# A change to a kernel

A Trainium2 kernel in raw Bass. Each change is traced through the code before it is run; then its result is given, and at the end why.

## The inputs

From the reference program:

~~~python
D_MODEL = 1024
BATCH = 1
SEQ = 1024
DEPTH = 2
N_A_LAYERS = DEPTH // 2
N_B_LAYERS = DEPTH - N_A_LAYERS
RET_HEADS = 4
RET_QK_DIM = D_MODEL // RET_HEADS
RET_V_DIM = 2 * D_MODEL // RET_HEADS
RET_CHUNK = 128
ROPE_BASE = 10000.0
SWA_HEADS = 16
SWA_KV_HEADS = 4
SWA_GROUP = SWA_HEADS // SWA_KV_HEADS
SWA_HEAD_DIM = 64
WINDOW = 128
BLOCK = WINDOW
REL_BUCKETS = 32
REL_MAX_DIST = 128
D_FF = 2816
CONV_WIDTH = 3
NORM_EPS = 1e-6
kernel_name = "yoco_retention_swa_sink_hybrid"
_drawn_inputs = setup_inputs
def setup_inputs(seed: int = 0) -> dict:
    key = jax.random.key(seed)
    ks = jax.random.split(key, 24)
    D, F = D_MODEL, D_FF
    nrm = lambda k, shape, s: jax.random.normal(k, shape, jnp.float32) * s
    ret_in_cols = 2 * RET_HEADS * RET_QK_DIM + 2 * RET_HEADS * RET_V_DIM
    return {
        "x": nrm(ks[0], (BATCH, SEQ, D), 1.0),
        "c": nrm(ks[1], (BATCH, D), 1.0),
        "norm_g": 1.0 + nrm(ks[2], (DEPTH, 4, D), 0.05),
        "ada_w": nrm(ks[3], (DEPTH, D, 6 * D), 0.1 * D ** -0.5),
        "ada_b": nrm(ks[4], (DEPTH, 6 * D), 0.01),
        "ret_w_in": nrm(ks[5], (N_A_LAYERS, D, ret_in_cols), D ** -0.5),
        "ret_w_out": nrm(ks[6], (N_A_LAYERS, RET_HEADS * RET_V_DIM, D), (RET_HEADS * RET_V_DIM) ** -0.5),
        "kv_norm_g": 1.0 + nrm(ks[7], (D,), 0.05),
        "kv_ada_w": nrm(ks[8], (D, 2 * D), 0.1 * D ** -0.5),
        "kv_ada_b": nrm(ks[9], (2 * D,), 0.01),
        "kv_w": nrm(ks[10], (D, 2 * SWA_KV_HEADS * SWA_HEAD_DIM), D ** -0.5),
        "swa_w_q": nrm(ks[11], (N_B_LAYERS, D, SWA_HEADS * SWA_HEAD_DIM), D ** -0.5),
        "swa_w_o": nrm(ks[12], (N_B_LAYERS, SWA_HEADS * SWA_HEAD_DIM, D), (SWA_HEADS * SWA_HEAD_DIM) ** -0.5),
        "swa_sinks": nrm(ks[13], (N_B_LAYERS, SWA_HEADS), 0.5),
        "rel_bias": nrm(ks[14], (REL_BUCKETS, SWA_HEADS), 0.5),
        "ffn_w_up": nrm(ks[15], (DEPTH, D, 2 * F), D ** -0.5),
        "ffn_conv_w": nrm(ks[16], (DEPTH, CONV_WIDTH, 2 * F), CONV_WIDTH ** -0.5),
        "ffn_conv_b": nrm(ks[17], (DEPTH, 2 * F), 0.01),
        "ffn_w_down": nrm(ks[18], (DEPTH, F, D), F ** -0.5),
    }
def setup_inputs(seed=0):
    import zlib
    import numpy as np
    out = dict(_drawn_inputs(seed))
    spreads = {}
    factors = {'swa_sinks': 8.0, 'ffn_conv_b': 4.106}
    for name, (base, spread) in spreads.items():
        noise = np.random.default_rng([zlib.crc32(name.encode()), seed]).standard_normal(out[name].shape)
        drawn = base * np.exp(spread * noise) if base else spread * noise
        out[name] = __import__('jax').numpy.asarray(drawn.astype(out[name].dtype))
    for name, factor in factors.items():
        out[name] = (out[name] * factor).astype(out[name].dtype)
    return out
~~~

## The kernel

This version passes the check below. Parts that the changes do not touch are left out, as marked.

~~~python
import math
from contextlib import ExitStack
import numpy as np
import concourse.bass as bass
from concourse import mybir
F32 = mybir.dt.float32
F32R = mybir.dt.float32r
ACT = mybir.ActivationFunctionType
ALU = mybir.AluOpType
AX = mybir.AxisListType
P = 128
D = 1024
S = 1024
KT = D // P
TT = S // P
HALF = 512
RH = 4
DK = D // RH
DV = 2 * D // RH
CH = 128
NC = S // CH
# ... lines 22 to 27 left out
FT = FF // P
# ... lines 29 to 31 left out
NVEC = 14
M_SH_M0, M_SC_M0, M_GT_M0, M_SH_F0, M_SC_F0, M_GT_F0, M_SH_KV, M_SC_KV = range(8)
M_SH_M1, M_SC_M1, M_GT_M1, M_SH_F1, M_SC_F1, M_GT_F1 = range(8, 14)
RET_SLOTS = 16
RET_UPS = 12
RET_ENTRIES = RET_SLOTS + 3 * KT
FFN_SLOTS = 6 * NG
KV_SLOTS = 4
SWA_SLOTS = 4
N_FFN0 = RET_SLOTS * RH
N_KV = N_FFN0 + FFN_SLOTS
N_SWA = N_KV + KV_SLOTS
N_FFN1 = N_SWA + SWA_SLOTS * KVH
N_SLOTS = N_FFN1 + FFN_SLOTS
U_FFN0 = RET_UPS * RH
U_KV = U_FFN0 + 4 * NG
U_SWA = U_KV + KV_SLOTS
U_FFN1 = U_SWA + 2 * KVH
ADA_UNITS = {0: 4, 1: 4, 3: 4, 4: 4, 6: 8}
RET_LOCAL = [j + sum(n for a, n in ADA_UNITS.items() if a < j) for j in range(RET_SLOTS)]
RET_FIRST = 3
D_FFN0 = 4 * RH
D_SWA = D_FFN0 + 2 * NG
D_FFN1 = D_SWA + 2 * KVH
# ... lines 56 to 63 stand in the diff
C_CB = C_CW + 2 * 3 * 2 * FT
N_COLS = C_CB + 2 * 2 * FT
T_XI = 0
T_GINV = T_XI + RH * CH
T_ZETA = T_GINV + RH
T_GC = T_ZETA + RH
T_TRI = T_GC + RH
T_ID = T_TRI + CH
T_ONES = T_ID + P
# ... lines 73 to 79 stand in the diff
    ctx = ExitStack()
    with ctx:
        offset = [nc.sbuf_base + (-nc.sbuf_base) % 32]
        def put(name, cols, dt=F32, at=None):
            where = offset[0] if at is None else at
            t = nc.alloc_sbuf_tensor_at(name, [P, cols], dt, offset=where)
            if at is None:
                offset[0] += 4 * cols + (-4 * cols) % 32
            return t, where
# ... lines 89 to 91 left out
        first = put("first", N_FIRST * 1024, at=h_at)[0].ap().rearrange("p (e c) -> p e c", e=N_FIRST)
        y_acc = put("y_acc", TT * D)[0].ap().rearrange("p (t d) -> p t d", t=TT)
# ... lines 94 to 96 left out
        qk = put("qk", 4 * S, at=g_at)[0].ap().rearrange("p (f s) -> p f s", f=4)
        turned = put("turned", 2 * 1024, at=g_at + 4 * 2 * S)[0].ap().rearrange("p (r c) -> p r c", r=2)
        raw = put("raw", 2 * 1024)[0].ap().rearrange("p (r c) -> p r c", r=2)
        W_hi = put("W_hi", 2 * 1024, F32R)[0].ap().rearrange("p (r c) -> p r c", r=2)
        W_lo = put("W_lo", 2 * 1024, F32R)[0].ap().rearrange("p (r c) -> p r c", r=2)
        scr = put("scratch", 4 * 1024)[0].ap().rearrange("p (f s) -> p f s", f=4)
        state = put("state", 2 * 1024)[0].ap().rearrange("p (r c) -> p r c", r=2)
# ... lines 104 to 109 stand in the diff
        ms = put("ms", 2 * TT)[0].ap()
        rs = put("rs", 2 * TT)[0].ap()
        small = put("small", 64)[0].ap()
# ... lines 113 to 119 stand in the diff
        on = put("on", 2 * DV)[0].ap().rearrange("p (r c) -> p r c", r=2)
        assert offset[0] <= nc.sbuf_usable_end, offset[0]
        offset[0] = shared_at
        qT = put("qT", 2 * S)[0].ap().rearrange("p (f s) -> p f s", f=2)
        kd = state[:, 0, :]
        vtok = put("vtok", NB * KVH * HD)[0].ap().rearrange("p (b c) -> p b c", b=NB)
# ... lines 126 to 135 left out
        ones = tab[:, T_ONES:T_ONES + P]
# ... lines 137 to 142 left out
        def bank(b, n=1):
            return ps[:, 512 * b:512 * (b + n)]
        def sem(name):
            return ctx.enter_context(nc.semaphore(name))
        landed = [sem("landed0"), sem("landed1")]
        first_in = [sem(f"first_in{i}") for i in range(4)]
        first_sum = sem("first_sum")
        used = sem("used")
        w_hi = sem("w_hi")
        slot_done = sem("slot_done")
        u_free = sem("u_free")
        d_ready, d_free = sem("d_ready"), sem("d_free")
        consts, tabs_in, apart = sem("consts"), sem("tabs_in"), sem("apart")
# ... lines 156 to 162 stand in the diff
        b_diag, b_row, b_gate = sem("b_diag"), sem("b_row"), sem("b_gate")
        b_sq, b_ms, b_rs, b_y, b_x, b_xn = (sem(n) for n in ("b_sq", "b_ms", "b_rs", "b_y", "b_x", "b_xn"))
        t_ready, h_tmp, h_hi, h_lo = sem("t_ready"), sem("h_tmp"), sem("h_hi"), sem("h_lo")
        rot_add = sem("rot_add")
        a_kt, a_vt, a_kv, a_s, a_m = (sem(n) for n in ("a_kt", "a_vt", "a_kv", "a_s", "a_m"))
        a_r, a_R, a_o, a_mv, a_ve, a_rs = (sem(n) for n in ("a_r", "a_R", "a_o", "a_mv", "a_ve", "a_rs"))
        a_on, a_ot, a_oe = (sem(n) for n in ("a_on", "a_ot", "a_oe"))
        g_sg, g_mul, g_hi, g_lo = (sem(n) for n in ("g_sg", "g_mul", "g_hi", "g_lo"))
        c_init = sem("c_init")
        kv_out, kv_vt, kv_vtok = sem("kv_out"), sem("kv_vt"), sem("kv_vtok")
        kd_in, bias_in, vg_in, ns_in = (sem(n) for n in ("kd_in", "bias_in", "vg_in", "ns_in"))
        r_set, r_in, r_mm, r_row, r_out = (sem(n) for n in ("r_set", "r_in", "r_mm", "r_row", "r_out"))
        s_qk, s_add, s_mx, s_ex = (sem(n) for n in ("s_qk", "s_add", "s_mx", "s_ex"))
        s_rd, s_p, s_pt, s_pa, s_pb = (sem(n) for n in ("s_rd", "s_p", "s_pt", "s_pa", "s_pb"))
        s_pv, s_oh, s_ol = (sem(n) for n in ("s_pv", "s_oh", "s_ol"))
        stream = stream_d.rearrange("e p c -> p e c")
# ... lines 179 to 182 left out
        def norm_at(layer, i):
            return C_NORM + (layer * 4 + i) * KT
        BOUNDARIES = [
# ... lines 186 to 200 left out
        def piece_landed(base, per, i, local):
            r = (base + local) % 2
            return r, 8 * per * i + 16 * ((base + local - r) // 2 + 1)
        LAST_TILES = [(0, 0), (1, 0), (0, 1), (1, 1)] + [(t, half) for t in range(2, TT) for half in range(2)]
        TILES_WITH = [1 + LAST_TILES.index((t, 1)) for t in range(TT)]
        modded = state.rearrange("p r (q c) -> p (r q) c", q=2)
        block = ctx.enter_context(nc.Block())
# ... lines 208 to 219 stand in the diff
                    sp.wait_ge(used, 2 * i + (r - 1))
                    sp.dma_start(raw[:, r:r + 1, :], stream[:, bass.ds(2 * i + r, 1), :]).then_inc(landed[r], 16)
        @block.tensor
        def _(pe):
            def weights(w, parts):
# ... lines 225 to 233 left out
            def up_ready(piece, u):
                pe.wait_ge(used, piece + 1)
# ... lines 236 to 242 left out
            def down_slot(piece, dslot, w, f0):
                pe.wait_ge(used, piece + 1)
                wh, wl = weights(w, 2)
                for t in range(TT):
# ... lines 247 to 249 left out
                    for f in range(2):
                        nc.tensor.matmul(o, G_hi[:, f0 + f, tok], wh[:, f, :], start=(f == 0), stop=False)
# ... lines 252 to 265 stand in the diff
                    pe.wait_ge(b_xn, xn_base + 4 * (half + 1))
                if turn_counts(number) + i >= 2:
                    pe.wait_ge(h_tmp, turn_counts(number) + i - 1)
                for t in range(4):
                    last = nc.tensor.transpose(bank(6 + k % 2)[:, P * t:P * (t + 1)],
                                               y_acc[:, 4 * half + t, P * k:P * (k + 1)], ident)
# ... lines 272 to 291 left out
            def last_downs(b, piece, dslot, f0, u_before):
                pe.wait_ge(used, piece + 1)
                for idx, (t, half) in enumerate(LAST_TILES):
                    if idx == 2:
                        gate_row(b, u_before)
                        pe.wait_ge(used, piece + 2)
# ... lines 298 to 306 left out
            def gate_row(b, u_before):
                pe.wait_ge(b_diag, b)
                pe.wait_ge(u_free, u_before + 2)
                for half in range(2):
# ... lines 311 to 326 stand in the diff
                if part == "turn":
                    if c > 0:
# ... lines 329 to 362 left out
                if part == "back":
                    pe.wait_ge(a_on, 8 * h + (c + 1))
                    if c > 0:
                        pe.wait_ge(a_oe, 8 * h + c)
                    for f in range(4):
                        last = nc.tensor.transpose(bank(7)[:, P * f:P * (f + 1)],
# ... lines 369 to 386 stand in the diff
                    if c < NC - 1:
                        retention_chunk(h, c + 1, "turn")
                        retention_chunk(h, c + 1, "scores")
                        retention_chunk(h, c, "state")
                    retention_chunk(h, c, "out")
                    if c > 0:
                        retention_chunk(h, c - 1, "back")
                for j in range(6, 10):
# ... lines 395 to 403 stand in the diff
                        down_slot(piece(j), 4 * h + (j - 10), j % 2, 0)
                    pe.wait_ge(g_lo, 4 * h + 4)
                    last_downs(1, piece(12), 4 * h + 2, 2, U_FFN0)
# ... lines 407 to 415 left out
            def ffn(n0, u0, d0, g0, number, b):
                def up_group(n, u, start=0):
                    for j in range(start, 4):
                        up_slot(n + (E_LATER + j), u + j, j)
                def down_group(n, dslot, group, parity):
                    pe.wait_ge(g_lo, g0 + 2 * group + 2)
                    for j in range(2):
                        down_slot(n + (E_LATER + j), dslot + j, j % 2, 2 * parity)
                first_pair(n0 + E_LATER, u0, number, b)
                up_group(n0, u0, start=2)
                with pe.Fori(0, NG // 2) as i:
                    n, u, d = n0 + 4 + 12 * i, u0 + 4 + 8 * i, d0 + 4 * i
                    up_group(n, u)
                    down_group(n + 4, d, 2 * i, 0)
                    up_group(n + 6, u + 4)
                    down_group(n + 10, d + 2, 2 * i + 1, 1)
                pe.wait_ge(g_lo, g0 + FT)
                last_downs(b + 1, n0 + (FFN_SLOTS - 2) + E_LATER, d0 + 2 * NG - 2, 0, u0 + 4 * NG)
# ... lines 434 to 509 left out
            def attention(g, last):
                n0, u0 = SWA_SLOTS * g + (N_SWA + 2), 2 * g + (U_SWA + 2)
                piece = n0 + E_LATER
                pe.wait_ge(u_free, u0 + 2)
# ... lines 514 to 545 left out
        def _(act):
            def split(n, piece, w):
                r, value = piece
                act.wait_ge(landed[r], value)
                act.wait_ge(slot_done, n + 1)
                nc.scalar.activation(W_hi[:, w, :], raw[:, r, :], ACT.Copy).then_inc(w_hi, 1)
            def sum_squares(b, of_x, t):
# ... lines 553 to 573 stand in the diff
                    half, k = i // KT, i % KT
                    act.wait_ge(h_tmp, turn_counts(number) + i + 1)
                    nc.scalar.activation(H_hi[:, k, HALF * half:HALF * (half + 1)], modded[:, i % 4, :],
                                         ACT.Copy).then_inc(h_hi, 1)
            def boundary(b, number, n, piece, d_slots, g_count):
                _, _, _, x_new, norm_g, _, _ = BOUNDARIES[b]
# ... lines 580 to 587 left out
                nc.scalar.activation(gate_sb[:, 0, :], bank(0, 2), ACT.Copy).then_inc(b_gate, 1)
                for i in range(TT + 2):
# ... lines 590 to 595 left out
                    if i >= 2:
                        t = i - 2
                        act.wait_ge(b_x, TT * (b - 1) + t + 1)
                        act.dma_start(x_new[P * t:P * (t + 1), :],
                                      scr[:, t % 4, :]).then_inc(x_out_sem[t % 4], 16)
# ... lines 601 to 606 left out
                    if i == TT and norm_g is not None:
                        turn_hi(number, range(4))
                if norm_g is not None:
                    normalise(b, TT - 1)
                    turn_hi(number, range(4, 2 * KT))
                for i in range(4):
# ... lines 613 to 630 stand in the diff
                n0 = RET_SLOTS * h + 2
                for j in range(12 if last else RET_SLOTS):
                    split(n0 + (j + 1), piece_landed(RET_FIRST, RET_ENTRIES, h, RET_LOCAL[j]), (j + 1) % 2)
                    if 3 <= j <= 6:
                        f = j - 3
                        act.wait_ge(slot_done, n0 + (j + 2))
                        if f == 0:
# ... lines 638 to 644 stand in the diff
                                nc.scalar.activation(k_sb[:, c % 2, :], bank(3)[:, 0:DK], ACT.Copy,
# ... lines 646 to 654 stand in the diff
                        f = j - 7
                        act.wait_ge(slot_done, n0 + (j + 2))
                        if f >= 2:
                            act.wait_ge(g_mul, 4 * h + f - 1)
                        nc.scalar.activation(state[:, f % 2, :], bank(2 * ((j - 1) % 2), 2),
                                             ACT.Silu).then_inc(u_free, 1)
                        act.wait_ge(g_mul, 4 * h + f + 1)
                        nc.scalar.activation(G_hi[:, f, :], scr[:, f, :], ACT.Copy).then_inc(g_hi, 1)
# ... lines 663 to 666 left out
            def ffn(layer, n0, u0, g0):
                def take(val, f, u, done, fp, buf, scratch_free=None):
                    act.wait_ge(slot_done, done)
                    if scratch_free is not None:
                        act.wait_ge(g_lo, scratch_free)
                    wcol = C_CW + (layer * 3 + 2) * 2 * FT + val * FT
                    bcol = C_CB + layer * 2 * FT + val * FT
                    act.sem_inc(apart, 1)
                    nc.scalar.activation(scr[:, 2 * fp + val, :], bank(2 * val, 2), ACT.Identity,
                                         bias=cols[:, bass.ds(f + bcol, 1)],
                                         scale=cols[:, bass.ds(f + wcol, 1)]).then_inc(c_init, 1)
                    if val:
                        act.wait_ge(u_free, u + 2)
                        nc.scalar.activation(scr[:, 2 * fp, :], scr[:, 2 * fp, :], ACT.Silu).then_inc(g_sg, 1)
                        act.wait_ge(g_mul, f + (g0 + 1))
                        nc.scalar.activation(G_hi[:, buf, :], scr[:, 2 * fp + 1, :], ACT.Copy).then_inc(g_hi, 1)
                for j in range(1, 4):
                    split(n0 + j + 1, piece_landed(n0 + E_LATER + 1, 0, 0, j), (j + 1) % 2)
                    take((j - 1) % 2, (j - 1) // 2, u0 + j - 1, n0 + j + 2, (j - 1) // 2, (j - 1) // 2)
                take(1, 1, u0 + 3, n0 + 6, 1, 1)
                with act.Fori(0, NG // 2) as i:
                    n, u = 12 * i + (n0 + 4), 8 * i + (u0 + 4)
                    for j in range(12):
                        split(n + (j + 1), piece_landed(n0 + 4 + E_LATER + 1, 12, i, j), (j + 1) % 2)
                        if j - 1 in BODY_UPS:
                            q = BODY_UPS.index(j - 1)
# ... lines 693 to 702 stand in the diff
                nc.scalar.activation(scr[:, j, :], bank(2 * (j % 2), 2), ACT.Copy).then_inc(u_free, 1)
            def split_later(n):
                split(n, piece_landed(n + E_LATER, 0, 0, 0), n % 2)
# ... lines 706 to 709 left out
            for f in range(2):
                act.dma_start(k_dram[P * f:P * (f + 1), :], scr[:, f, :]).then_inc(kv_out, 16)
            act.wait_ge(r_mm, 1)
            nc.scalar.activation(brow[0:QH, :], bank(4)[0:QH, 0:ML], ACT.Copy).then_inc(r_row, 1)
            act.wait_ge(r_row, 1)
            act.dma_start(bias_dram.rearrange("h (r m) -> h r m", m=ML),
                          brow[0:QH, :].unsqueeze(1).to_broadcast([QH, P, ML])).then_inc(r_out, 16)
# ... lines 717 to 721 left out
            for b in range(NB):
                act.wait_ge(kv_vt, b + 1)
                nc.scalar.activation(vtok[:, b, :], bank(4 + b % 2)[:, 0:2 * P], ACT.Copy).then_inc(kv_vtok, 1)
# ... lines 725 to 727 left out
            def load_keys_and_bias(g):
                for half in range(2):
                    act.dma_start(kd[HD * half:HD * (half + 1), :], k_dram[bass.ds(HD * g, HD), :]).then_inc(kd_in, 16)
                act.dma_start(bias, bias_rows[bass.ds(4 * g, 4), :, :].rearrange("h p c -> p h c")).then_inc(bias_in, 16)
            def take_q(n, i):
                act.wait_ge(slot_done, n + 3)
                nc.scalar.activation(qT[:, i, :], bank(2 * i, 2), ACT.Copy, scale=HD ** -0.5).then_inc(u_free, 1)
# ... lines 735 to 738 left out
            def attention(g, last):
# ... lines 740 to 743 left out
                for s in range(NB + 5):
                    if s < NB:
                        act.wait_ge(s_mx, NB * g + (s + 1))
                        w0 = 0 if s > 0 else BLK
                        for hd in range(4):
                            e = scr[:, s % 4, 256 * hd + w0:256 * hd + 256]
                            nc.scalar.activation(e, e, ACT.Exp, bias=stat[:, s % 4, 1, hd:hd + 1],
                                                 accum_out=stat[:, s % 4, 2, hd:hd + 1])
                        nc.scalar.activation(stat[:, s % 4, 3, :], stat[:, s % 4, 4, :], ACT.Exp).then_inc(s_ex, 1)
                    if 4 <= s < NB + 3:
                        act.wait_ge(s_pt, NB * g + (s - 2))
                        nc.scalar.activation(turned[:, (s - 3) % 2, 0:512], bank(6), ACT.Copy).then_inc(s_pa, 1)
                    if s >= 5:
                        b = s - 5
                        act.wait_ge(s_pv, NB * g + (b + 1))
                        nc.scalar.activation(G_hi[:, 0:2, BLK * b:BLK * (b + 1)],
                                             bank(4 + b % 2)[:, 0:256].rearrange("p (f s) -> p f s", f=2),
                                             ACT.Copy).then_inc(s_oh, 1)
# ... lines 762 to 775 left out
        def _(v):
            links = [0]
            def link(ins):
                links[0] += 1
                ins.then_inc(dve, 1)
                v.wait_ge(dve, links[0])
            def split(n, r, w):
# ... lines 783 to 800 stand in the diff
                                                      cols[:, g_col:g_col + KT], ALU.add, ALU.mult)
            def turn_tmp(number, shift, units):
                for i in units:
# ... lines 804 to 807 left out
                    nc.vector.tensor_scalar(modded[:, i % 4, :], bank(6 + k % 2),
                                            amul[:, k:k + 1], mods[:, KT * shift + k:KT * shift + k + 1],
                                            ALU.mult, ALU.add).then_inc(h_tmp, 1)
            def boundary(b, number, n, dslot):
# ... lines 812 to 817 stand in the diff
                nc.vector.tensor_tensor(gate_sb[:, 1, :].rearrange("p (k f) -> p k f", k=KT),
                                        ident.unsqueeze(1).to_broadcast([P, KT, P]),
                                        gvec.unsqueeze(2).to_broadcast([P, KT, P]), ALU.mult).then_inc(b_diag, 1)
                def add_to_residual(t):
                    v.wait_ge(b_rs, squares_done(b, False, t))
                    nc.vector.scalar_tensor_tensor(y_acc[:, t, :], y_acc[:, t, :], rs[:, t:t + 1],
                                                   gate_sb[:, 0, :], ALU.mult, ALU.mult).then_inc(b_y, 1)
                    v.wait_ge(b_y, TT * (b - 1) + t + 1)
                    v.wait_ge(x_in_sem[t % 4], 16 * (2 * b + t // 4 + 1))
                    nc.vector.tensor_tensor(scr[:, t % 4, :], scr[:, t % 4, :], y_acc[:, t, :],
                                            ALU.add).then_inc(b_x, 1)
                done = 0
                for i in range(TT):
                    for idx in range(done, TILES_WITH[i]):
                        t, half = LAST_TILES[idx]
# ... lines 833 to 837 left out
                        nc.vector.tensor_tensor(y, bank(4 + idx % 2), y, ALU.add).then_inc(d_free, 1)
# ... lines 839 to 850 left out
            def add_tile(t, half, ready, value):
                v.wait_ge(ready, value)
                y = y_acc[:, t, HALF * half:HALF * (half + 1)]
                nc.vector.tensor_tensor(y, bank(4 + t % 2), y, ALU.add).then_inc(d_free, 1)
            def down_step(n, dslot, half, others):
                others = list(others)
                for t in range(TT):
# ... lines 858 to 860 left out
                        add_tile(t, half, slot_done, n + 3)
                    if others:
# ... lines 863 to 886 stand in the diff
                x = bank(2 * part, 2)
                sin_to, cos_to = scr[:, 2 * i + part, :], qk[:, 2 * i + part, :]
                nc.vector.tensor_tensor(cos_to, x, rope[:, 0, :], ALU.mult)
                nc.vector.tensor_tensor(sin_to, x, rope[:, 1, :], ALU.mult).then_inc(u_free, 1)
            split(2, 0, 0)
            v.wait_ge(rope_in, 16)
            rotate(0, 0, 0)
# ... lines 894 to 901 stand in the diff
                    if 10 <= j < 14:
                        down_step(n0 + j, 4 * h + (j - 10), j % 2, [next_split])
                    else:
                        next_split()
                    if j <= 2:
# ... lines 907 to 919 stand in the diff
                                                           tab[:, bass.ds(h + T_GINV, 1)], tri,
                                                           ALU.mult, ALU.mult).then_inc(a_m, 1)
                        masked(0)
                        for c in range(NC):
                            if c < NC - 1:
# ... lines 925 to 929 left out
                                else:
                                    v.wait_ge(a_R, 7 * h + c)
                                    nc.vector.scalar_tensor_tensor(new, state[:, c % 2, :],
                                                                   tab[:, bass.ds(h + T_GC, 1)], bank(0, 2),
                                                                   ALU.mult, ALU.add).then_inc(a_R, 1)
# ... lines 935 to 937 left out
                            v.sem_inc(apart, 1)
                            nc.vector.bn_aggr(mv[:, c % 2, :], bn6).then_inc(a_mv, 1)
                            v.wait_ge(a_rs, 8 * h + (c + 1))
                            nc.vector.tensor_scalar(on[:, c % 2, :], bank(4 + c % 2), mv[:, c % 2, 0:1],
                                                    rv[:, c % 2:c % 2 + 1], ALU.subtract, ALU.mult).then_inc(a_on, 1)
# ... lines 943 to 947 left out
            def ffn(layer, n0, u0, d0, zero):
                c0 = 2 * FT * layer
                def conv(val, f, q, fp):
                    dst, src = scr[:, 2 * fp + val, :], bank(2 * val, 2)
                    col = C_CW + layer * 3 * 2 * FT + val * FT
                    def one_back():
                        v.wait_ge(c_init, q + (c0 + 1))
                        nc.vector.scalar_tensor_tensor(dst[:, 1:], src[:, :S - 1],
                                                       cols[:, bass.ds(f + (col + 2 * FT), 1)], dst[:, 1:],
                                                       ALU.mult, ALU.add).then_inc(conv_mid, 1)
                    def two_back():
                        v.wait_ge(conv_mid, q + (c0 + 1))
                        nc.vector.scalar_tensor_tensor(dst[:, 2:], src[:, :S - 2],
                                                       cols[:, bass.ds(f + col, 1)], dst[:, 2:],
                                                       ALU.mult, ALU.add).then_inc(u_free, 1)
                    return [one_back, two_back]
                def run(steps):
                    for step in steps:
                        step()
                for j in range(1, 4):
                    split(n0 + j + 1, (j + 1) % 2, (j + 1) % 2)
                    run(conv((j - 1) % 2, (j - 1) // 2, j - 1, (j - 1) // 2))
                run(conv(1, 1, 3, 1))
                v.wait_ge(y_zero, zero)
                with v.Fori(0, NG // 2) as i:
                    n = 12 * i + (n0 + 4)
                    for j in range(12):
                        work = [lambda: split(n + (j + 1), (j + 1) % 2, (j + 1) % 2)]
                        if j - 1 in BODY_UPS:
                            q = BODY_UPS.index(j - 1)
                            work += conv(q % 2, 4 * i + (2 + q // 2), 8 * i + (4 + q), (q // 2) % 2)
                        if j in BODY_UPS:
                            run(work)
                        else:
                            dslot = 4 * i + (d0 + (j - 4 if j < 6 else j - 8))
                            down_step(n + j, dslot, j % 2, work)
# ... lines 984 to 1045 left out
        def _(gp):
            def root_mean_squares(b, part):
# ... lines 1048 to 1052 left out
                for of_x, t in {"all": order, "first": order[:-1], "last": order[-1:]}[part]:
                    col, count = t + TT * of_x, squares_done(b, of_x, t)
# ... lines 1055 to 1079 left out
            with gp.Fori(0, RH) as h:
                u0 = RET_UPS * h
# ... lines 1082 to 1098 left out
                for f in range(4):
                    gp.wait_ge(u_free, u0 + (8 + f + 3))
                    gp.tensor_tensor(scr[:, f, :], scr[:, f, :], state[:, f % 2, :], ALU.mult).then_inc(g_mul, 1)
# ... lines 1102 to 1106 left out
            gp.dma_start(nsink, sinks_d.to_broadcast([P, QH])).then_inc(ns_in, 16)
            def ffn(layer, u0, g0):
                def tile(f, u, fp, buf):
                    gp.wait_ge(g_sg, f + (FT * layer + 1))
                    gp.wait_ge(u_free, u + 3)
                    m = scr[:, 2 * fp + 1, :]
                    gp.tensor_tensor(m, m, scr[:, 2 * fp, :], ALU.mult).then_inc(g_mul, 1)
                    gp.wait_ge(g_hi, f + (g0 + 1))
                    gp.tensor_tensor(G_lo[:, buf, :], m, G_hi[:, buf, :].bitcast(F32),
                                     ALU.subtract).then_inc(g_lo, 1)
                for f in range(2):
                    tile(f, u0 + 2 * f + 1, f, f)
                with gp.Fori(0, NG // 2) as i:
                    for q in range(4):
                        tile(4 * i + (2 + q), 8 * i + (u0 + 4 + 2 * q + 1), q % 2, (2 + q) % 4)
# ... lines 1122 to 1125 left out
            with gp.Fori(0, KVH) as g:
                gp.wait_ge(slot_done, SWA_SLOTS * g + (N_SWA + 2))
                gp.tensor_copy(vg, vtok[:, :, bass.ds(HD * g, HD)]).then_inc(vg_in, 1)
                for s in range(NB):
# ... lines 1130 to 1132 left out
                    gp.tensor_tensor(e, e, stat[:, s % 4, 5, :].unsqueeze(2).to_broadcast([P, 4, 256 - w0]),
                                     ALU.mult).then_inc(s_p, 1)
# ... lines 1135 to 1163 left out
def _up(w, f):
    return w[:, f].reshape(KT, P, P).transpose(1, 0, 2).reshape(P, 1024)
# ... lines 1166 to 1172 stand in the diff
    win, wout = a["ret_w_in"][0], a["ret_w_out"][0]
    slots = []
    for h in range(RH + 1):
        if h > 0:
            slots += [_down(wout, 4 * (h - 1) + 2 * g, half) for g in range(2) for half in range(2)]
        if h < RH:
# ... lines 1179 to 1181 left out
    def ffn(layer):
        up, down, made = a["ffn_w_up"][layer], a["ffn_w_down"][layer], []
        def ups(g):
            return [_up(up, slice(P * (f + FT * val), P * (f + FT * val + 1))) for f in (2 * g, 2 * g + 1)
                    for val in range(2)]
        def downs(g):
            return [_down(down, 2 * g, half) for half in range(2)]
        made += ups(0)
        for g in range(1, NG):
            made += ups(g) + downs(g - 1)
        return made + downs(NG - 1)
# ... lines 1193 to 1205 left out
    first, units = units[:N_FIRST], units[N_FIRST:]
    pieces, slots = slots[:RET_FIRST], slots[RET_FIRST:]
    for h in range(RH):
        for j in range(RET_SLOTS if h < RH - 1 else RET_SLOTS - 2):
            pieces.append(slots.pop(0))
            pieces += units[:ADA_UNITS.get(j, 0)]
            units = units[ADA_UNITS.get(j, 0):]
    pieces += slots
# ... lines 1214 to 1220 stand in the diff
    import concourse.bacc as bacc
    from concourse.bass_utils import run_bass_kernel_spmd
    a = {name: np.asarray(value) for name, value in inputs.items()}
# ... lines 1224 to 1230 stand in the diff
    args = [nc.dram_tensor(f"in_{name}", value.shape, mybir.dt.from_np(value.dtype), kind="ExternalInput").ap()
            for name, value in arrays.items()]
    out = nc.dram_tensor("out", (S, D), F32, kind="ExternalOutput").ap()
    trunk(nc, *args, out)
    run = run_bass_kernel_spmd(nc, [{f"in_{name}": value for name, value in arrays.items()}], core_ids=[0])
    return run.results[0]["out"].reshape(1, S, D)
~~~

## The check

Each version is built for the chip and then run in the instruction-level simulator with its race detector on. The run must end, and the outputs must be finite and agree with the reference within bounds. A version can fail by a data race, a semaphore race, a deadlock, NaN or inf, wrong values, a read of memory that it has not written, or a refusal by the build. The simulator fills memory that was never written with NaN and refuses most reads of bytes that still belong to an earlier tile. The race detector takes semaphore waits and drains, with what follows from them, as order. Queue order serves between TensorE's matmuls and transposes, except in the row-tile case below; on another engine it does not order a compute instruction's write after an earlier compute instruction's read, whatever the distance. It also counts as data races, when nothing orders them, two engines on one PSUM bank and 32-partition quadrant, reads included; two matmuls from different row tiles of one tiling mode into one bank and quadrant; and two Pool instructions in which different Q7 cores both read or both write the same 16 partitions, the cores being counted from each operand's start partition. A wait on an engine's compute instruction covers its earlier compute instructions. Most reads of SBUF or PSUM bytes last written under another tensor's name are refused, padding included.

## Change 1, to the kernel above

~~~diff
--- before.py
+++ after.py
@@ -56,8 +56,7 @@
 N_FIRST = 2 * KT
 E_LATER = (NVEC - 2) * KT
 N_ENTRIES = N_SLOTS + E_LATER
-C_C = 0
-C_ADAB = C_C + KT
+C_ADAB = 0
 C_NORM = C_ADAB + NVEC * KT
 C_KVN = C_NORM + 8 * KT
 C_CW = C_KVN + KT
@@ -73,7 +72,7 @@
 N_TAB = T_ONES + P
 BODY_UPS = (0, 1, 2, 3, 6, 7, 8, 9)
 ML = 384
-def trunk(nc, x_in, cols_d, first_d, stream_d, sinks_d, rel_d, rope_d, tab_d, hot_d, out):
+def trunk(nc, x_in, c_d, cols_d, first_d, stream_d, sinks_d, rel_d, rope_d, tab_d, hot_d, out):
     x_mid = [nc.dram_tensor(f"x_mid{i}", (S, D), F32).ap() for i in range(3)]
     k_dram = nc.dram_tensor("k_dram", (2 * P, S), F32).ap()
     bias_dram = nc.dram_tensor("bias_dram", (QH, P * ML), F32).ap()
@@ -104,6 +103,7 @@
         cols = put("cols", N_COLS)[0].ap()
         tab = put("tab", N_TAB)[0].ap()
         mods = put("mods", NVEC * KT)[0].ap()
+        ada_sum = put("ada_sum", KT)[0].ap()
         amul = put("amul", KT)[0].ap()
         gvec = put("gvec", KT)[0].ap()
         ssq = put("ssq", 2 * TT)[0].ap()
@@ -113,7 +113,7 @@
         shared_at = offset[0]
         rope = put("rope", 2 * S)[0].ap().rearrange("p (r s) -> p r s", r=2)
         gate_sb = put("gate", 2 * S, at=shared_at)[0].ap().rearrange("p (r s) -> p r s", r=2)
-        acc = put("acc", 1024)[0].ap()
+        c_row = put("c_row", D)[0].ap()
         v_sb = put("v_sb", 2 * DV)[0].ap().rearrange("p (r c) -> p r c", r=2)
         k_sb = put("k_sb", 2 * DK)[0].ap().rearrange("p (r c) -> p r c", r=2)
         sm = put("sm", 2 * CH)[0].ap().rearrange("p (r c) -> p r c", r=2)
@@ -156,7 +156,7 @@
         rope_in = sem("rope_in")
         dve, rd_link, mx_link = sem("dve"), sem("rd_link"), sem("mx_link")
         a_bn, conv_mid = sem("a_bn"), sem("conv_mid")
-        ada_red, ada_out = sem("ada_red"), sem("ada_out")
+        ada_out = sem("ada_out")
         y_zero = sem("y_zero")
         x_in_sem = [sem(f"x_in{i}") for i in range(4)]
         x_out_sem = [sem(f"x_out{i}") for i in range(4)]
@@ -208,12 +208,14 @@
         @block.sync
         def _(sp):
             for t in range(4):
-                sp.dma_start(scr[:, t, :], x_in[P * t:P * (t + 1), :]).then_inc(x_in_sem[t], 16)
+                sp.dma_start(y_acc[:, t, :], x_in[P * t:P * (t + 1), :]).then_inc(x_in_sem[t], 16)
             for i in range(4):
                 part = slice(N_FIRST // 4 * i, N_FIRST // 4 * (i + 1))
                 sp.dma_start(first[:, part, :], first_units[:, part, :]).then_inc(first_in[i], 16)
             for e in range(2):
                 sp.dma_start(raw[:, e, :], stream[:, e, :]).then_inc(landed[e], 16)
+            for t in range(4, TT):
+                sp.dma_start(y_acc[:, t, :], x_in[P * t:P * (t + 1), :]).then_inc(x_in_sem[t % 4], 16)
             sp.dma_start(rope, rope_d).then_inc(rope_in, 16)
             with sp.Fori(1, N_ENTRIES // 2) as i:
                 for r in range(2):
@@ -252,14 +254,6 @@
                         nc.tensor.matmul(o, G_hi[:, f0 + f, tok], wl[:, f, :], start=False, stop=False)
                         last = nc.tensor.matmul(o, G_lo[:, f0 + f, tok], wh[:, f, :], start=False, stop=(f == 1))
                     last.then_inc(d_ready if t < TT - 1 else slot_done, 1)
-            def ada_reduce(v, piece):
-                pe.wait_ge(used, piece + 1)
-                if not isinstance(v, int) or v > 0:
-                    pe.wait_ge(ada_out, v)
-                for k in range(KT):
-                    last = nc.tensor.matmul(bank(7)[:, k:k + 1], acc[:, P * k:P * (k + 1)], ones[:, 0:1],
-                                            start=True, stop=True)
-                last.then_inc(ada_red, 1)
             def turn(number, i, xn_base):
                 half, k = i // KT, i % KT
                 if k == 0:
@@ -311,16 +305,7 @@
                     last = nc.tensor.matmul(bank(half), ones, gate_sb[:, 1, HALF * half:HALF * (half + 1)],
                                             start=True, stop=True)
                 last.then_inc(b_row, 1)
-            pe.wait_ge(tabs_in, 32)
-            for vec, sums in enumerate((acc, state[:, 1, :])):
-                pe.wait_ge(first_sum, KT * (vec + 1))
-                if vec:
-                    pe.wait_ge(ada_out, vec)
-                for k in range(KT):
-                    last = nc.tensor.matmul(bank(7)[:, k:k + 1], sums[:, P * k:P * (k + 1)], ones[:, 0:1],
-                                            start=True, stop=True)
-                last.then_inc(ada_red, 1)
-            pe.wait_ge(ada_out, 2)
+            pe.wait_ge(tabs_in, 48)
             first_pair(0, 0, 0, 0)
             def retention_chunk(h, c, part):
                 tok = slice(CH * c, CH * (c + 1))
@@ -369,18 +354,14 @@
                                                    on[:, c % 2, P * f:P * (f + 1)], ident)
                     last.then_inc(a_ot, 1)
             def retention_head(h, last):
-                u0, v0 = RET_UPS * h + 2, 3 * h + 2
+                u0 = RET_UPS * h + 2
                 def piece(j):
                     return RET_ENTRIES * h + (RET_FIRST + (RET_LOCAL[j - 1] if j > 0 else -1))
                 for j in range(6):
                     up_slot(piece(j), u0 + j, j)
-                    if j == 2:
-                        ada_reduce(v0, piece(2) + 4)
-                ada_reduce(v0 + 1, piece(5) + 4)
                 pe.wait_ge(u_free, u0 + 8)
                 pe.wait_ge(rot_add, 5 * h + 5)
                 pe.wait_ge(d_free, 4 * TT * h + 2)
-                pe.wait_ge(ada_out, v0 + 2)
                 retention_chunk(h, 0, "turn")
                 retention_chunk(h, 0, "scores")
                 for c in range(NC):
@@ -395,9 +376,6 @@
                     up_slot(piece(j), u0 + j, j)
                     if j == 6:
                         retention_chunk(h, NC - 1, "back")
-                    if j == 7:
-                        pe.wait_ge(a_oe, 8 * h + 8)
-                        ada_reduce(v0 + 2, piece(7) + 8)
                 if last:
                     pe.wait_ge(g_lo, 4 * h + 2)
                     for j in range(10, 12):
@@ -553,21 +531,20 @@
                 count = squares_done(b, of_x, t)
                 if count > 1:
                     act.wait_ge(b_sq, count - 1)
-                src, col = (scr[:, t % 4, :], TT + t) if of_x else (y_acc[:, t, :], t)
+                src, col = (scr[:, t % 4, :] if b > 0 else y_acc[:, t, :], TT + t) if of_x else (y_acc[:, t, :], t)
                 nc.scalar.activation(bank(4 if of_x and t >= 6 else 2, 2), src, ACT.Square,
                                      accum_out=ssq[:, col:col + 1]).then_inc(b_sq, 1)
             def load_x(b, t):
                 act.dma_start(scr[:, t % 4, :],
                               BOUNDARIES[b][2][P * t:P * (t + 1), :]).then_inc(x_in_sem[t % 4], 16)
             def load_next(b, old):
-                if b > 0:
-                    act.wait_ge(x_out_sem[old], 16 * (2 * (b - 1) + 1))
+                act.wait_ge(x_out_sem[old], 16 * (2 * (b - 1) + 1))
                 if BOUNDARIES[b][4] is not None:
                     act.wait_ge(b_xn, TT * b + old + 1)
                 load_x(b, old + 4)
             def normalise(b, t):
                 act.wait_ge(b_rs, squares_done(b, True, t))
-                nc.scalar.activation(y_acc[:, t, :], scr[:, t % 4, :], ACT.Copy,
+                nc.scalar.activation(y_acc[:, t, :], scr[:, t % 4, :] if b > 0 else y_acc[:, t, :], ACT.Copy,
                                      scale=rs[:, TT + t:TT + t + 1]).then_inc(b_xn, 1)
             def turn_hi(number, units):
                 for i in units:
@@ -613,18 +590,16 @@
                     act.wait_ge(x_out_sem[i], 16 * 2 * b)
             act.dma_start(cols, cols_d).then_inc(tabs_in, 16)
             act.dma_start(tab, tab_d).then_inc(tabs_in, 16)
-            act.wait_ge(tabs_in, 32)
-            nc.scalar.activation(small[:, 32:32 + KT], cols[:, C_C:C_C + KT], ACT.Silu).then_inc(consts, 1)
-            for t in range(TT + 1):
-                if t < TT:
-                    act.wait_ge(x_in_sem[t % 4], 16 * (t // 4 + 1))
-                    sum_squares(0, True, t)
-                if t > 0:
-                    normalise(0, t - 1)
-                if 2 <= t < 6:
-                    load_next(0, t - 2)
-            for n in range(2):
-                split(n, piece_landed(n, 0, 0, 0), n)
+            act.dma_start(c_row, c_d.to_broadcast([P, D])).then_inc(tabs_in, 16)
+            act.wait_ge(tabs_in, 48)
+            nc.scalar.activation(c_row, c_row, ACT.Silu).then_inc(consts, 1)
+            for t in range(TT):
+                if t == 4:
+                    for n in range(2):
+                        split(n, piece_landed(n, 0, 0, 0), n)
+                act.wait_ge(x_in_sem[t % 4], 16 * (t // 4 + 1))
+                sum_squares(0, True, t)
+                normalise(0, t)
             turn_hi(0, range(2 * KT))
             split(2, piece_landed(2, 0, 0, 0), 0)
             def retention_head(h, last):
@@ -638,7 +613,7 @@
                             act.wait_ge(rot_add, 5 * h + 5)
                         nc.scalar.activation(scr[:, f, :], bank(2 * ((j - 1) % 2), 2), ACT.Copy).then_inc(u_free, 1)
                     if j == 6:
-                        for c in range(NC + 1):
+                        for c in range(NC + 2):
                             if c < NC:
                                 act.wait_ge(a_kt, 8 * h + c + 1)
                                 act.sem_inc(apart, 1)
@@ -646,9 +621,9 @@
                                                      scale=tab[:, bass.ds(h + T_ZETA, 1)]).then_inc(a_kv, 1)
                                 act.wait_ge(a_vt, 8 * h + c + 1)
                                 nc.scalar.activation(v_sb[:, c % 2, :], bank(6), ACT.Copy).then_inc(a_kv, 1)
-                            if c > 0:
-                                act.wait_ge(a_ot, 8 * h + c)
-                                nc.scalar.activation(scr[:, :, CH * (c - 1):CH * c],
+                            if c > 1:
+                                act.wait_ge(a_ot, 8 * h + (c - 1))
+                                nc.scalar.activation(scr[:, :, CH * (c - 2):CH * (c - 1)],
                                                      bank(7).rearrange("p (f s) -> p f s", f=4),
                                                      ACT.Copy).then_inc(a_oe, 1)
                     if 7 <= j <= 10:
@@ -693,10 +668,10 @@
                             f = 4 * i + (2 + q // 2)
                             take(q % 2, f, u + q, n + (j + 2), (q // 2) % 2, (2 + q // 2) % 4,
                                  f + (g0 - 1) if q % 2 == 0 else None)
+            ffn(0, N_FFN0, U_FFN0, 4 * RH)
             act.wait_ge(r_set, 1)
             act.dma_start(rel[0:32, :], rel_d).then_inc(r_in, 16)
             act.dma_start(hot[0:33, :], hot_d).then_inc(r_in, 16)
-            ffn(0, N_FFN0, U_FFN0, 4 * RH)
             boundary(2, 2, N_KV - 2, N_KV - 2 + E_LATER, D_SWA, 4 * RH + FT)
             def take_kv(j):
                 act.wait_ge(slot_done, N_KV + j + 3)
@@ -783,18 +758,15 @@
                 v.wait_ge(w_hi, n + 1)
                 nc.vector.tensor_tensor(W_lo[:, w, :], raw[:, r, :], W_hi[:, w, :].bitcast(F32),
                                         ALU.subtract).then_inc(used, 1)
-            def ada_unit(k, piece, before):
+            def weighted_sum(weights, out):
+                return nc.vector.scalar_tensor_tensor(weights, weights, 1.0, c_row, ALU.mult, ALU.mult, accum_out=out)
+            def ada_unit(k, piece):
                 r, value = piece
                 v.wait_ge(landed[r], value)
-                c_k = small[:, 32 + k:33 + k]
-                if k == 0:
-                    nc.vector.tensor_scalar(acc, raw[:, r, :], c_k, None, ALU.mult).then_inc(used, 1)
-                else:
-                    v.wait_ge(used, before)
-                    nc.vector.scalar_tensor_tensor(acc, raw[:, r, :], c_k, acc, ALU.mult, ALU.add).then_inc(used, 1)
-            def ada_column(vec):
-                v.wait_ge(ada_red, vec + 1)
-                nc.vector.tensor_tensor(mods[:, bass.ds(KT * vec, KT)], bank(7)[:, 0:KT],
+                weighted_sum(raw[:, r, :], ada_sum[:, k:k + 1]).then_inc(used, 1)
+            def ada_column(vec, piece):
+                v.wait_ge(used, piece + 1)
+                nc.vector.tensor_tensor(mods[:, bass.ds(KT * vec, KT)], ada_sum,
                                         cols[:, bass.ds(KT * vec + C_ADAB, KT)], ALU.add).then_inc(ada_out, 1)
             def gain(dst, scale, g_col):
                 return nc.vector.scalar_tensor_tensor(dst, mods[:, KT * scale:KT * (scale + 1)], 1.0,
@@ -812,6 +784,7 @@
                 norm_y, gate, _, _, norm_g, scale, shift = BOUNDARIES[b]
                 if b != 3:
                     split(n + 1, (n + 1) % 2, 1)
+                v.wait_ge(ada_out, NVEC - 2)
                 if norm_g is not None:
                     link(gain(amul, scale, norm_g))
                 link(gain(gvec, gate, norm_y))
@@ -863,24 +836,15 @@
                         others.pop(0)()
             v.wait_ge(consts, 1)
             for e in range(N_FIRST):
-                vec, k = e // KT, e % KT
                 if e % 4 == 0:
                     v.wait_ge(first_in[e // 4], 16)
-                sums, c_k = (acc, state[:, 1, :])[vec], small[:, 32 + k:33 + k]
-                if k == 0:
-                    nc.vector.tensor_scalar(sums, first[:, e, :], c_k, None, ALU.mult).then_inc(first_sum, 1)
-                else:
-                    v.wait_ge(first_sum, e)
-                    nc.vector.scalar_tensor_tensor(sums, first[:, e, :], c_k, sums, ALU.mult,
-                                                   ALU.add).then_inc(first_sum, 1)
-            for vec in range(2):
-                v.wait_ge(ada_red, vec + 1)
-                link(nc.vector.tensor_tensor(mods[:, KT * vec:KT * (vec + 1)], bank(7)[:, 0:KT],
-                                             cols[:, C_ADAB + KT * vec:C_ADAB + KT * (vec + 1)], ALU.add))
-                v.sem_inc(ada_out, 1)
-            link(gain(amul, M_SC_M0, norm_at(0, 0)))
+                weighted_sum(first[:, e, :], mods[:, e:e + 1]).then_inc(first_sum, 1)
             for n in range(2):
                 split(n, n, n)
+            v.wait_ge(first_sum, N_FIRST)
+            link(nc.vector.tensor_tensor(mods[:, 0:N_FIRST], mods[:, 0:N_FIRST], cols[:, C_ADAB:C_ADAB + N_FIRST],
+                                         ALU.add))
+            link(gain(amul, M_SC_M0, norm_at(0, 0)))
             turn_tmp(0, M_SH_M0, range(2 * KT))
             def rotate(n, i, part):
                 v.wait_ge(slot_done, n + 3)
@@ -894,8 +858,9 @@
             def retention_head(h, last):
                 n0, vec0 = RET_SLOTS * h + 2, 3 * h + 2
                 def next_unit(j, i, k):
-                    at = RET_LOCAL[j] + 1 + i
-                    ada_unit(k, piece_landed(RET_FIRST, RET_ENTRIES, h, at), RET_ENTRIES * h + (RET_FIRST + at))
+                    ada_unit(k, piece_landed(RET_FIRST, RET_ENTRIES, h, RET_LOCAL[j] + 1 + i))
+                def column_done(vec, j):
+                    ada_column(vec, RET_ENTRIES * h + (RET_FIRST + RET_LOCAL[j] + ADA_UNITS[j]))
                 for j in range(12 if last else RET_SLOTS):
                     def next_split():
                         split(n0 + (j + 1), (RET_FIRST + RET_LOCAL[j]) % 2, (j + 1) % 2)
@@ -907,13 +872,15 @@
                         rotate(n0 + (j - 1), (j + 1) // 2, (j + 1) % 2)
                     if j == 15:
                         rotate(n0 + 14, 0, 0)
-                    if j in (3, 7):
-                        ada_column(vec0 + (0 if j == 3 else 2))
+                    if j == 3:
+                        column_done(vec0, 1)
+                    if j == 7:
+                        column_done(vec0 + 2, 6)
                     if j in (0, 1, 3, 4):
                         for i in range(4):
                             next_unit(j, i, i + 4 * (j in (1, 4)))
                     if j == 6:
-                        ada_column(vec0 + 1)
+                        column_done(vec0 + 1, 4)
                         def masked(c):
                             v.wait_ge(a_s, 8 * h + (c + 1))
                             nc.vector.scalar_tensor_tensor(sm[:, c % 2, :], bank(2)[:, 0:CH],
@@ -1166,7 +1133,7 @@
 def _down(w, f, half):
     return w[P * f:P * (f + 2), HALF * half:HALF * (half + 1)].reshape(2, P, HALF).transpose(1, 0, 2).reshape(P, 1024)
 def _ada(w, v, k):
-    return w[P * k:P * (k + 1), D * v:D * (v + 1)]
+    return w[:, D * v + P * k:D * v + P * (k + 1)].T
 def _stream(a):
     vectors = [(a["ada_w"][0], v) for v in range(6)] + [(a["kv_ada_w"], v) for v in range(2)] \
         + [(a["ada_w"][1], v) for v in range(6)]
@@ -1214,7 +1181,7 @@
     assert len(pieces) == N_ENTRIES and not units
     return np.stack(first), np.stack(pieces)
 def _columns(a):
-    vectors = [a["c"].reshape(-1), a["ada_b"][0], a["kv_ada_b"], a["ada_b"][1], a["norm_g"].reshape(-1), a["kv_norm_g"],
+    vectors = [a["ada_b"][0], a["kv_ada_b"], a["ada_b"][1], a["norm_g"].reshape(-1), a["kv_norm_g"],
                a["ffn_conv_w"].reshape(-1), a["ffn_conv_b"].reshape(-1)]
     return np.ascontiguousarray(np.concatenate(vectors).reshape(N_COLS, P).T)
 def kernel(**inputs):
@@ -1224,7 +1191,7 @@
     rope, tab, hot = _tables()
     first, stream = _stream(a)
     arrays = {
-        "x": np.ascontiguousarray(a["x"][0]), "cols": _columns(a), "first": first, "stream": stream,
+        "x": np.ascontiguousarray(a["x"][0]), "c": a["c"], "cols": _columns(a), "first": first, "stream": stream,
         "sinks": a["swa_sinks"], "rel": a["rel_bias"], "rope": rope, "tab": tab, "hot": hot,
     }
     nc = bacc.Bacc("TRN2", target_bir_lowering=False, num_devices=1)
~~~

### Trace

1. The hunks in order.
- Constants: `C_C` goes, so `C_ADAB = 0`, and `cols` loses 8 columns.
- `trunk` gains `c_d`.
- New SBUF `ada_sum` [P, 8]. `acc` becomes `c_row` [P, 1024] at the same place and size. Semaphore `ada_red` goes.
- SP: x tiles 0..3 now go to `y_acc`. Tiles 4..7 are added after the `raw` loads, on `x_in_sem[t % 4]`.
- PE: `ada_reduce` and its bank 7 matmuls go, with the waits on `used`, `ada_out` and `a_oe`. `tabs_in` rises to 48.
- ACT: `sum_squares` and `normalise` use `y_acc` for b = 0. `load_next` loses its `b > 0` test. The prologue loop drops `load_next(0, ..)` and takes the two splits at t == 4. `a_oe` copies move one chunk later. The `r_in` DMAs move behind `ffn(0, ..)`.
- DVE: `weighted_sum` with `accum_out`, new `ada_unit` and `ada_column`, a wait on `ada_out` in `boundary`, a new prologue, and `column_done` at j = 3, 6, 7.
- Host: `_ada` is transposed, `_columns` drops c, and "c" is added to the arrays.

2. Space. `ada_sum` adds 32 bytes and `cols` sheds 32. `c_row` has the 4096 bytes that `acc` had. The total does not move.

3. Host data. `_ada` now gives [128 outputs, 1024 inputs], and `c_row` holds silu(c) on every partition. The sum over the free axis in partition p is therefore output 128k + p, which is the layout of `cols` at `KT * vec + C_ADAB`. Argument order: "x", "c", "cols" match `x_in, c_d, cols_d`. Shape [1, 1024] broadcasts to [P, D]. The values agree, provided `accum_out` sums; the Trainium skill does not say which operation that builder's accumulator uses, but the change depends on a sum.

4. `c_row`: who writes it before the first read? The ACT queue's DMA raises `tabs_in`, the third of three 16s, and ACT waits for the full 48 before the in-place Silu. DVE waits `consts` 1. PE also waits 48. All three DMAs must have landed for 48, so partial counts do not matter. `vtok` later covers these bytes, but the 96 streamed units (24 per head over 4 heads) are all used in retention, well before.

5. The x tiles. SP issues, with no wait anywhere in between:
`sp.dma_start(y_acc[:, t, :], x_in[...]).then_inc(x_in_sem[t], 16)` for t = 0..3, then four `first` DMAs, two `raw` DMAs, then for t = 4..7 `.then_inc(x_in_sem[t % 4], 16)`.
So `x_in_sem[0]` gets 16 from tile 0 and 16 from tile 4, both possibly in flight. The reader is `act.wait_ge(x_in_sem[t % 4], 16 * (t // 4 + 1))`: at t = 0 it waits for 16, at t = 4 for 32.
Question: can the wait for 16 be met by parts of both? The Trainium skill's DMA page says that completion is not FIFO per issuing engine, and that two DMAs in flight sharing one semaphore let a wait for the first be filled by early completions of the second. Nothing holds tile 4's DMA until ACT has passed its wait for tile 0.

6. Does something else order tile 4 behind the wait for tile 0? In the old code tiles 4..7 came from `load_next(0, t - 2)`, which waits `b_xn` old + 1; that increment follows `normalise`, which follows the wait for 16. That chain went with the removed `if 2 <= t < 6` lines. The SP block before the Fori has no `wait_ge`. ACT's own wait on `tabs_in` delays only ACT. So for each of the four semaphores a wait at 16 can be met by increments of two different DMAs. The waits at 32 take the full total and are sound. The suspicion stands: a semaphore race, in place at the very start, on every schedule that the code permits, and with it a possible early read of `y_acc[:, 0, :]`.

7. Are shared counts used that way elsewhere? `landed[r]` is refilled only after `sp.wait_ge(used, 2 * i + (r - 1))`, and `used` follows the consumer's wait. `first_in` has one semaphore per part. `tabs_in` is waited at its total. The x tiles are the place where a partial count meets two open DMAs.

8. Later counts of `x_in_sem`. After the prologue each stands at 32; boundary 1 waits `16 * (2 * b + t // 4 + 1)` = 48 at t = 0. The numbers fit. `load_next` with b >= 1 waits `16 * (2 * (b - 1) + 1)`; b = 0 is no longer called in the printed lines.

9. `normalise(0, t)` in place: `sum_squares` reads `y_acc[:, t, :]` and raises `b_sq`, GpSimd's statistics follow in left-out lines, and `b_rs` is waited before the write. PE `turn` waits `b_xn`. The order closes there.

10. The splits at t == 4. Split n = 0 waits `landed[0]` 16 and `slot_done` 1. GpSimd's setup before that sits in left-out lines; the earlier prologue also ran such splits, with the same counts. DVE does `first` sums before its splits and needs ACT only for `consts` and `w_hi`. `turn_tmp` follows. No cycle shows in the printed lines.

11. `ada_sum` between vectors. At j == 3 DVE runs `column_done(vec0, 1)`, which waits `used` for the last unit of the vector and reads all eight columns of `ada_sum`. Directly after it, `next_unit(3, 0, 0)` calls `weighted_sum(..., ada_sum[:, 0:1])`, which writes column 0. Its only wait is `landed[r]` for piece `RET_LOCAL[3] + 1`. That DMA was released by `used` through piece `RET_LOCAL[3] - 1`, the split of j = 2, issued before the column's read. No wait covers the read, and queue order on Vector is not taken as order for a write after a read. Formerly `acc` was read by PE and `ada_red` covered it. This is a data race, a second fault, met in head 0 after the prologue.

12. PE's removed waits and bank 7. "back" writes bank 7 after `a_oe` 8h + c. With the ACT copies one chunk later, iteration c takes chunk c - 2 for c up to 9; PE issues `back(c - 1)` at trip c, and the last back comes after `up_slot` j = 6. `a_kv` for c + 1 comes before the copy of c - 1, so no cycle is visible.

13. Weighing. The shared `x_in_sem` count is met first, at the first x tile, and is independent of timing. The `ada_sum` write after read comes next, in the first retention head. The forecast is a failure by a semaphore race, with a data race as the nearest alternative.

Verdict before the run: it fails with a semaphore race (chance of passing: 5 in 100).

### Result

The version failed with a semaphore race.

~~~text
SemaphoreRace: Activation (I-6204) waits for semaphore $124 x_in0 >= 16, which can be met by SP (I-90) (incremented it to 16) and also by SP (I-100) (incremented it to 32): on hardware the wait may pass after either.
~~~

## Trying a fix

Steps 5 and 6 found this: on `x_in0`, I-90 is tile 0's load and I-100, tenth after it, tile 4's, both open at Activation's wait for 16. SP must see 16 before each second load. Step 11's unordered `ada_sum` rewrite needs a wait on `ada_out`.

~~~diff
--- before.py
+++ after.py
@@ -216,4 +216,5 @@
                 sp.dma_start(raw[:, e, :], stream[:, e, :]).then_inc(landed[e], 16)
             for t in range(4, TT):
+                sp.wait_ge(x_in_sem[t % 4], 16)
                 sp.dma_start(y_acc[:, t, :], x_in[P * t:P * (t + 1), :]).then_inc(x_in_sem[t % 4], 16)
             sp.dma_start(rope, rope_d).then_inc(rope_in, 16)
@@ -769,4 +770,5 @@
                 nc.vector.tensor_tensor(mods[:, bass.ds(KT * vec, KT)], ada_sum,
                                         cols[:, bass.ds(KT * vec + C_ADAB, KT)], ALU.add).then_inc(ada_out, 1)
+                v.wait_ge(ada_out, vec + (1 - N_FIRST // KT))
             def gain(dst, scale, g_col):
                 return nc.vector.scalar_tensor_tensor(dst, mods[:, KT * scale:KT * (scale + 1)], 1.0,
~~~

Each second tile's increments now follow the 16 that Activation counts, for all four semaphores, and SP waits only on its own loads. Vector columns start at vector 2, so the wait is for `vec - 1`, reaching 12 at the last, as `boundary` expects. It orders every `ada_sum` rewrite after the column's read. No space changes. The remaining risks are a `tabs_in` wait or a bank order in left-out lines, and the accumulator's operation. Chance of passing: 80 in 100.

The patched version passed the check.

The run confirms that both edits together satisfy the check; neither was tested alone, and the patched version was not run on a chip. The patch cures the shared count. It gives up having tiles t and t + 4 in flight together, and `rope` and the refills of `raw` queue behind. "SP must see 16 before each second load" is too strong: a semaphore per tile, each waited at 16, also separates the counts.

## Why change 1 failed

The rule is in the message, and the Trainium skill's DMA page agrees: one semaphore per in-flight slot, since early engine completions of a later DMA fill the count. An increment ordered after those that a wait counted is safe. A chip is harmed too: `sum_squares` could read a tile not fully landed. In the earlier kernel, `load_next(0, t - 2)` issued the second load only after `b_xn`.

For step 11's rewrite, the try's "needs a wait on `ada_out`" is too strong as well: a wait, before the rewrite, on any later Vector compute instruction would also cover the column's read.

The trace in hindsight. Steps 5 and 6 decided it, and they hold. Step 8's 48 at boundary 1 recounts correctly, 16 * (2 + 0 + 1), and the patch leaves that count alone. Step 3 assumed that `accum_out` sums; steps 9 and 10 rested partly on left-out lines; the pass of the patched version, which keeps them, supports all three in the simulator only. Step 11 holds by the code, but no run reported its fault: the failing run stopped at the semaphore race, and the patched version already waits on `ada_out` after each column, for 1 at vector 2.

To carry over. When loads are moved to a queue that issues them without waits, check each semaphore that two of them share: a wait for the first one's 16 is unsound unless the second one's issue is ordered after that wait or after the first one's full 16.
